# A change to a kernel

A Trainium2 kernel in Tile. Each change is traced through the code before it is run; then its result is given, and at the end why.

## The inputs

From the reference program:

~~~python
D_MODEL = 1024
BATCH = 1
SEQ = 256
DEPTH = 1
D_MIX = D_MODEL
HG_WIDTH = D_MIX // 2
HG_DK = 128
HG_DV = 128
HG_HEADS = HG_WIDTH // HG_DV
HG_CHUNK = 64
NSA_WIDTH = D_MIX - HG_WIDTH
NSA_DH = 64
NSA_HEADS = NSA_WIDTH // NSA_DH
NSA_KV_HEADS = 2
NSA_GROUP = NSA_HEADS // NSA_KV_HEADS
CMP_LEN = 32
CMP_STRIDE = 16
SLC_LEN = 64
SLC_TOPK = 16
WIN = 512
Q_BLOCK = 128
PLE_DIM = 256
PEER_HEADS = 8
PEER_NKEYS = 128
PEER_N = PEER_NKEYS * PEER_NKEYS
PEER_DKEY = 256
PEER_TOPK = 16
PEER_TOKEN_BLOCK = 128
EPS = 1e-6
KV_WIDTH = NSA_KV_HEADS * NSA_DH
SPLIT_SIZES = (HG_WIDTH, HG_WIDTH, HG_WIDTH, HG_WIDTH, NSA_WIDTH,
               KV_WIDTH, KV_WIDTH, KV_WIDTH, KV_WIDTH, KV_WIDTH, KV_WIDTH, 3 * NSA_HEADS)
SPLIT_POINTS = tuple(int(v) for v in np.cumsum(SPLIT_SIZES)[:-1])
D_IN = int(sum(SPLIT_SIZES))
DEPTH_2 = 2
SB_HEADS = 8
SB_HEAD_DIM = 64
SB_WIDTH = SB_HEADS * SB_HEAD_DIM
RET_HEADS = 4
RET_HEAD_DIM = 128
RET_WIDTH = RET_HEADS * RET_HEAD_DIM
def setup_inputs(seed=0):
    out = dict(first_inputs(seed))
    for name, value in second_inputs(seed + 1).items():
        if name != "x":
            out[name + "_2"] = value
    return out
def setup_inputs(seed=0):
    import zlib
    import numpy as np
    out = dict(_drawn_inputs(seed))
    spreads = {}
    factors = {'hg_lb_logits': 4.315,
     'hg_out_norm': 3.004,
     'nsa_q_norm': 2.741,
     'nsa_k_norm': 2.976,
     'ple_gate_norm': 8.0,
     'sb_q_gain_2': 8.0,
     'sb_k_gain_2': 8.0,
     'ret_out_gain_2': 7.243,
     'gla_b_alpha_2': 3.708,
     'gla_out_gain_2': 7.808,
     'ffn_norm_g_2': 3.412,
     'ffn_conv_b_2': 8.0}
    for name, (base, spread) in spreads.items():
        noise = np.random.default_rng([zlib.crc32(name.encode()), seed]).standard_normal(out[name].shape)
        drawn = base * np.exp(spread * noise) if base else spread * noise
        out[name] = __import__('jax').numpy.asarray(drawn.astype(out[name].dtype))
    for name, factor in factors.items():
        out[name] = (out[name] * factor).astype(out[name].dtype)
    return out
~~~

## The kernel

This version passes the check below. Parts that the changes do not touch are left out, as marked.

~~~python
import itertools
import math
from contextlib import ExitStack
import numpy as np
import concourse.bass as bass
import concourse.tile as tile
from concourse import mybir
F32 = mybir.dt.float32
F32R = mybir.dt.float32r
BF16 = mybir.dt.bfloat16
F16 = mybir.dt.float16
U32 = mybir.dt.uint32
# ... lines 13 to 15 left out
P = 128
T = 256
D = 1024
KT = 8
# ... lines 20 to 27 left out
for _n, _w in (("mix_norm", 8), ("out1", 8), ("ffn_norm", 8), ("ple_norm", 8), ("mix_g0", 8), ("mix_g1", 8),
               ("ffn_g0", 8), ("ffn_g1", 8), ("out_even", 8), ("out_odd", 8), ("nsa_q", 1), ("nsa_k", 3),
# ... lines 30 to 33 left out
CST = ["ident", "iota", "seg_ref", "seg_cum", "seg_rest", "after", "before", "ones"]
WSCALE = 2.0 ** 14
AHEAD = 3
class Kern:
    def __init__(self, ctx, nc, tc, A):
        self.nc, self.tc, self.A = nc, tc, A
# ... lines 40 to 43 left out
        self.xs = pool("xs")
# ... lines 45 to 48 left out
    def consts(self):
        nc, A = self.nc, self.A
# ... lines 51 to 54 left out
        for g in range(2):
            for th in range(2):
                cs = slice(g * 512, (g + 1) * 512)
                (nc.scalar if g else nc.sync).dma_start(self.h[:, th, cs], A["x"][:, th, cs])
# ... lines 59 to 65 left out
    def log_exp_tables(self):
        with ExitStack() as es:
            if self.last_act is not None:
# ... lines 69 to 81 left out
    def ps(self):
        return self.smp.tile([P, 512], F32, name="sm", tag="sm")
    def wload(self, src, cols=1024, lo_eng=None):
        self.ahead(AHEAD)
# ... lines 86 to 88 left out
    def ahead(self, n):
        while len(self.early) < n and self.feed:
            self.early.append(self.wload_now(*self.feed.pop(0)))
# ... lines 92 to 100 left out
    def load_early(self):
        A = self.A
        first = {"mix1": lambda: [A["w_in_m"][0, i] for i in range(2)], "peer": lambda: [A["peer_wq"][i] for i in range(2)],
                 "ple": lambda: [A["ple_proj"][i] for i in range(2)], "even": lambda: [A["even_in"][0, i] for i in range(2)],
                 "ffn0": lambda: [A["ffn_up"][0, 0, i] for i in range(2)], "ffn1": lambda: [A["ffn_up"][1, 0, i] for i in range(2)],
                 "odd": lambda: [A["odd_ga"], A["odd_in"][0, 0]]}
        if self.stage is not None:
            self.early = [self.wload_now(w, w.shape[-1], eng) for w, eng in zip(first[self.stage](), (self.nc.gpsimd, None))]
    def mm3(self, ps, a, b, start, stop):
        mm = self.nc.tensor.matmul
        mm(ps, a[0], b[0], start=start, stop=False)
        mm(ps, a[1], b[0], start=False, stop=False)
        mm(ps, a[0], b[1], start=False, stop=stop)
    def mm_chunk(self, accs, xs, w, ks, ncol, first, last, kb0=0):
        xh, xl = xs
        wh, wl = w
        for th in range(2):
            ts = slice(th * P, (th + 1) * P)
            for kk, k in enumerate(ks):
                cs = slice((kb0 + kk) * ncol, (kb0 + kk + 1) * ncol)
                self.mm3(accs[th], (xh[:, k, ts], xl[:, k, ts]), (wh[:, cs], wl[:, cs]),
                         first and kk == 0, last and kk == len(ks) - 1)
    def lin_m(self, xs, chunks, kbs, ncol, ahead_of_last=None):
        accs = [self.accum()[:, :ncol] for _ in range(2)]
        k = 0
        for c, (src, kb) in enumerate(zip(chunks, kbs)):
            w = self.wload(src, kb * ncol)
            if c == len(chunks) - 1 and ahead_of_last is not None:
                ahead_of_last()
            self.mm_chunk(accs, xs, w, range(k, k + kb), ncol, c == 0, c == len(chunks) - 1)
            k += kb
            self.tick()
        return accs
    def defer(self, chunks, fn):
        self.deferred.append([chunks, fn])
    def spread(self, gen, rate=1.0):
        self.spreading.append([gen, rate, 0.0])
    def tick(self):
        for d in self.deferred:
            d[0] -= 1
        ready = [d for d in self.deferred if d[0] <= 0]
        self.deferred = [d for d in self.deferred if d[0] > 0]
        for d in ready:
            d[1]()
        for g in list(self.spreading):
            g[2] += g[1]
            while g[2] >= 1.0:
                g[2] -= 1.0
                if next(g[0], self) is self:
                    self.spreading.remove(g)
                    break
    def flush(self):
        while self.deferred:
            self.tick()
# ... lines 155 to 160 stand in the diff
    def lin_s(self, xs, src, ps):
        self.lin_s_k(xs, self.wload(src), ps, range(KT))
    def lin_s_k(self, xs, w, ps, ks):
        xh, xl = xs
        wh, wl = w
        mm = self.nc.tensor.matmul
        for k in ks:
            cs = slice(k * P, (k + 1) * P)
            mm(ps, wh[:, cs], xh[:, k, :], start=k == 0, stop=False)
            mm(ps, wh[:, cs], xl[:, k, :], start=False, stop=False)
            mm(ps, wl[:, cs], xh[:, k, :], start=False, stop=k == KT - 1)
    def lin_s_pair(self, xs, srcs, pss):
        ws = [self.wload(src) for src in srcs]
        for ks in (range(4), range(4, 8)):
            for w, ps in zip(ws, pss):
                self.lin_s_k(xs, w, ps, ks)
    def new_xs(self):
        return [self.xs.tile([P, KT, T], F32R, name=n, tag=n) for n in ("xh", "xl")]
    def split(self, xs, k, ts, ps, gain):
        nc = self.nc
        xh, xl = xs[0][:, k, ts], xs[1][:, k, ts]
        if gain is None:
            nc.scalar.activation(xh, ps, AF.Copy)
            nc.vector.tensor_tensor(xl, ps, xh.bitcast(F32), op=ALU.subtract)
        else:
            g = self.v(gain, k)
            return [nc.scalar.activation(xh, ps, AF.Identity, scale=g),
                    nc.vector.scalar_tensor_tensor(xl, ps, g, xh.bitcast(F32), op0=ALU.mult, op1=ALU.subtract)]
    def diag(self, r, th):
        dg = self.small.tile([P, P], F32, name="diag", tag="diag", bufs=1)
        self.nc.vector.tensor_scalar(dg, self.c["ident"], r[:, th:th + 1], None, op0=ALU.mult)
        return dg
    def entry(self, g):
        nc = self.nc
        if self.next is None:
# ... lines 196 to 199 left out
        for k in range(4 * g, 4 * g + 4):
            ps = self.ps()
            for th in range(2):
                nc.tensor.transpose(ps[:, th * P:(th + 1) * P], self.h[:, th, k * P:(k + 1) * P], self.c["ident"])
            last = self.split(self.nx, k, slice(0, T), ps[:, :T], self.next)
# ... lines 205 to 213 left out
            nc.vector.tensor_tensor(s2, ss[:, :, 0], ss[:, :, 1], op=ALU.add)
            nc.vector.tensor_scalar(s2, s2, 1.0 / D, EPS, op0=ALU.mult, op1=ALU.add)
            nc.gpsimd.tensor_tensor(r, s2, self.mhalf.to_broadcast([P, 2]), op=ALU.pow)
            nc.vector.tensor_scalar(n, r, -1.0, None, op0=ALU.mult)
            self.rs = [r[:, th:th + 1] for th in range(2)]
            self.nrs = [n[:, th:th + 1] for th in range(2)]
            self.r2 = r
    def leave(self, th, g):
        if self.next is None:
            cs = slice(g * 512, (g + 1) * 512)
            self.nc.sync.dma_start(self.out[:, th, cs], self.h[:, th, cs])
    def rstd_rows(self, pool):
        nc = self.nc
        ones = pool.tile([P, P], F32, name="ones_sq")
        nc.gpsimd.memset(ones, 1.0)
        ps = self.ps()
        for th in range(2):
            nc.tensor.matmul(ps[:, th * P:(th + 1) * P], ones, self.diag(self.r2, th), start=True, stop=True)
        bc = pool.tile([P, T], F32, name="rstd_rows")
        nc.scalar.activation(bc, ps[:, :T], AF.Copy)
        return bc
    def add_h(self, acc, th, g, scale=None):
        hs = self.h[:, th, g * 512:(g + 1) * 512]
        if scale is None:
# ... lines 238 to 257 stand in the diff
                        self.entry(0)
                    self.mm_chunk(accs[g], xs, wc, (2 * cc, 2 * cc + 1), 512, n == 0 and c == 0, n == 1 and c == 1)
                    self.tick()
                if n == 1:
                    for th in range(2):
                        self.add_h(accs[g][th], th, g)
                        self.leave(th, g)
        self.entry(1)
    def head_rstd(self, src, n, d, p=P, tag="sq", scale=None):
        nc = self.nc
        sq = self.wk.tile([P, 512], F32, name="sq", tag=tag, bufs=2 if tag == "sq" else 1)
        nc.scalar.activation(sq[:p, :n * d], src, AF.Square, scale=1.0 if scale is None else scale)
        ss = self.small.tile([P, 16], F32, name="hss", tag="hss" + tag)
        nc.vector.tensor_reduce(ss[:p, :n], sq[:p, :n * d].rearrange("p (n d) -> p n d", n=n), axis=AX.X, op=ALU.add)
        r = self.small.tile([P, 16], F32, name="hrs", tag="hrs" + tag)
        nc.vector.tensor_scalar(ss[:p, :n], ss[:p, :n], 1.0 / d, EPS, op0=ALU.mult, op1=ALU.add)
        nc.gpsimd.tensor_tensor(r[:p, :n], ss[:p, :n], self.mhalf[:p].to_broadcast([p, n]), op=ALU.pow)
        return r[:p, :n]
    def sigmoid(self, out, src, neg):
        nc = self.nc
        nc.scalar.activation(out, src, AF.Exp, scale=neg)
        nc.scalar.activation(out, out, AF.Ln, bias=1.0)
        nc.scalar.activation(out, out, AF.Exp, scale=-1.0)
    def heads_T(self, acc, dst, th, gain):
        nc = self.nc
# ... lines 283 to 286 left out
        def rest():
            ps = self.ps()
            for j in range(4):
                nc.tensor.transpose(ps[:, j * P:(j + 1) * P], qn[:, j * P:(j + 1) * P], self.c["ident"])
            nc.scalar.activation(dst[:, :, th * P:(th + 1) * P], ps.rearrange("p (j t) -> p j t", j=4), AF.Identity, scale=gain)
        self.defer(2 + th, rest)
    def mix1(self):
        nc, tc, A = self.nc, self.tc, self.A
        xs = self.nx
        with ExitStack() as es:
            mp = es.enter_context(tc.tile_pool(name="mix1", bufs=1))
            wk = self.wk = es.enter_context(tc.tile_pool(name="mix1w", bufs=3))
# ... lines 299 to 304 left out
            mixed = mp.tile([P, 2, D], F32, name="mixed")
# ... lines 306 to 308 left out
            accs = self.lin_512(xs, A["w_in_m"], 0)
# ... lines 310 to 313 left out
            accs = self.lin_512(xs, A["w_in_m"], 1)
            for th in range(2):
# ... lines 316 to 322 left out
                def rest(th=th, kn=kn):
                    ps = self.ps()
                    for b in range(2):
                        nc.tensor.transpose(ps[:, b * P:(b + 1) * P], kn[:, b * P:(b + 1) * P], self.c["ident"])
# ... lines 327 to 329 left out
                self.defer(2 + th, rest)
# ... lines 331 to 359 left out
            self.spread(bnd)
# ... lines 361 to 371 left out
            next(comp)
            self.spread(comp)
            logf = mp.tile([P, 2, 512], F32, name="logf")
            key = mp.tile([P, 2, 512], F32, name="key")
            accs = self.lin_512(xs, A["w_in_m"], 2)
            self.finish(comp)
            self.finish(bnd)
            cps.close()
            hp_ = es.enter_context(tc.tile_pool(name="hg", bufs=1))
            nsa = self.nsa(wk, qT, kT, vsb, kcT, vblk, gates, bias, cbias, cmask, mixed)
            self.spread(nsa, 1.5)
# ... lines 383 to 389 left out
            qs = hp_.tile([P, 2, 512], F32, name="qs")
            accs = self.lin_512(xs, A["w_in_m"], 3)
            for th in range(2):
                sg = wk.tile([P, 512], F32, name="sg", tag="w512")
                self.sigmoid(sg, accs[th], self.nrs[th])
                nc.vector.scalar_tensor_tensor(qs[:, th], accs[th], self.rs[th], sg, op0=ALU.mult, op1=ALU.mult)
            E1 = hp_.tile([P, 4, T], F32, name="E1")
            E2 = hp_.tile([P, 4, T], F32, name="E2")
            E3 = hp_.tile([P, 4, T], F32, name="E3")
            kin = hp_.tile([P, 2, 512], F32, name="kin")
            dl = hp_.tile([P, 4, 4], F32, name="dl")
            def decays():
                for th in range(2):
                    ts = slice(th * P, (th + 1) * P)
                    for hp in range(2):
                        ps = self.ps()
                        for i in range(2):
                            h = 2 * hp + i
                            nc.tensor.matmul(ps[:, i * T:(i + 1) * T], logf[:, th, h * P:(h + 1) * P], seg, start=True, stop=True)
                        pv = ps.rearrange("p (h w t) -> p h w t", h=2, w=2)
                        hs = slice(2 * hp, 2 * hp + 2)
                        nc.scalar.activation(E1[:, hs, ts], pv[:, :, 0], AF.Exp)
                        nc.scalar.activation(E2[:, hs, ts], pv[:, :, 0], AF.Exp, scale=-1.0)
                        nc.scalar.activation(E3[:, hs, ts], pv[:, :, 1], AF.Exp)
                    yield
                    self.decayed_key(key, kin, E2, logf, th, ts)
                    nc.vector.tensor_copy(dl[:, :, 2 * th:2 * th + 2], E3[:, :, ts].rearrange("p h (c t) -> p h c t", c=2)[:, :, :, 63])
                    self.decayed_query(qs, th, ts, [E1, E3])
                    yield
            dec = decays()
            self.spread(dec)
            vh = hp_.tile([P, 2, 512], F32, name="vh")
            accs = self.lin_512(xs, A["w_in_m"], 4)
# ... lines 423 to 429 stand in the diff
                self.gate(logf[:, th], accs[th], th)
# ... lines 431 to 437 stand in the diff
        self.sigmoid(sg, acc, self.nrs[th])
        nc.vector.scalar_tensor_tensor(out, acc, self.rs[th], sg, op0=ALU.mult, op1=ALU.mult)
    def decayed_query(self, qs, th, ts, Es):
        nc = self.nc
        ps = self.ps()
        for h in range(4):
            nc.tensor.transpose(ps[:, h * P:(h + 1) * P], qs[:, th, h * P:(h + 1) * P], self.c["ident"])
        for E in Es:
            nc.vector.scalar_tensor_tensor(E[:, :, ts], ps.rearrange("p (h t) -> p h t", h=4), 128 ** -0.5, E[:, :, ts],
                                           op0=ALU.mult, op1=ALU.mult)
    def decayed_key(self, key, kin, E2, logd, th, ts):
        nc = self.nc
        ps = self.ps()
        nc.tensor.matmul(ps, self.c["seg_rest"], logd[:, th], start=True, stop=True)
        er = self.wk.tile([P, 512], F32, name="er", tag="w512")
        nc.scalar.activation(er, ps, AF.Exp)
        nc.gpsimd.tensor_tensor(kin[:, th], key[:, th], er, op=ALU.mult)
        ps = self.ps()
        for h in range(4):
            nc.tensor.transpose(ps[:, h * P:(h + 1) * P], key[:, th, h * P:(h + 1) * P], self.c["ident"])
        nc.vector.tensor_tensor(E2[:, :, ts], ps.rearrange("p (h t) -> p h t", h=4), E2[:, :, ts], op=ALU.mult)
    def compress(self, cp, accs, gates, w1, w2, pe, bmask, kcT, vblk):
        nc, wk = self.nc, self.wk
        X = cp.tile([P, 2, 2, 2, 16, 8], F32, name="cmpx")
        for th in range(2):
# ... lines 463 to 468 left out
            for a in range(4):
                nc.tensor.transpose(ps[:, a * P:(a + 1) * P], ct[:, a * P:(a + 1) * P], self.c["ident"])
            pv = ps.rearrange("p (k g n l u) -> p k g n l u", k=2, g=2, n=8, l=8)
            for kv in range(2):
                for hf in range(2):
                    for u in range(2):
                        pr = slice(u * 64, (u + 1) * 64)
# ... lines 476 to 478 left out
        ps = self.ps()
# ... lines 480 to 490 left out
        nc.scalar.activation(hu, hu, AF.Exp, scale=-2.0 * math.sqrt(2.0 / math.pi))
        nc.vector.tensor_scalar(hu, hu, 1.0, None, op0=ALU.add)
        nc.vector.reciprocal(hu, hu)
        hk = cp.tile([64, 2, 16], F32, name="hk")
        hv = cp.tile([64, 4, 2, 16], F32, name="hv")
        nc.gpsimd.memset(hk, 0.0)
        nc.gpsimd.memset(hv, 0.0)
        h4 = lambda t, kv: t[:, kv * 30:(kv + 1) * 30].rearrange("p (g n) -> p g n", g=2)
        nc.vector.tensor_tensor(hk[:, :, :15], h4(hx, 0), h4(hu, 0), op=ALU.mult)
        nc.vector.tensor_tensor(hv[:, :, :, :15], h4(hx, 1)[:, None].to_broadcast([64, 4, 2, 15]),
                                h4(hu, 1)[:, None].to_broadcast([64, 4, 2, 15]), op=ALU.mult)
        yield
        ps = self.ps()
        nc.tensor.matmul(ps[:32, :64], hk.rearrange("p g n -> p (g n)"), w2[:, 0, :], start=True, stop=True)
        r = self.head_rstd(ps[:32, :64], 1, 64, p=32)
        kc = wk.tile([32, 2, 64], F32, name="kc", tag="kc")
        nc.vector.tensor_scalar(kc, ps[:32, :64][:, None, :].to_broadcast([32, 2, 64]), r, None, op0=ALU.mult)
        ps = self.ps()
        nc.tensor.matmul(ps[:, :64], hv.rearrange("p j g n -> p (j g n)"), w2[:, 1, :], start=True, stop=True)
        nc.vector.tensor_tensor(vblk, ps[:, :64][:, None, :].to_broadcast([P, 8, 64]),
                                bmask[:, :, None].to_broadcast([P, 8, 64]), op=ALU.mult)
        yield
        ps = self.ps()
        nc.tensor.transpose(ps[:, :32], kc.rearrange("p u d -> p (u d)"), self.c["ident"][:32, :32])
        nc.gpsimd.memset(kcT, 0.0)
# ... lines 516 to 522 stand in the diff
        hb = 4 // nb
        S = []
        prev = None
        for c in range(3):
            th, r0 = c // 2, (c % 2) * 64
            s = pool.tile([P, W], F32, name=f"S{c}")
            for b in range(nb):
                ps = self.ps()
                for i in range(hb):
                    h = b * hb + i
                    nc.tensor.matmul(ps[:, i * dv:(i + 1) * dv], kin[r0:r0 + 64, th, h * P:(h + 1) * P],
                                     v[r0:r0 + 64, th, h * dv:(h + 1) * dv], start=True, stop=True)
                if prev is None:
                    nc.scalar.activation(s[:, b * 512:(b + 1) * 512], ps, AF.Copy)
                else:
                    for i in range(hb):
                        h = b * hb + i
                        nc.vector.scalar_tensor_tensor(s[:, h * dv:(h + 1) * dv], prev[:, h * dv:(h + 1) * dv],
                                                       dl[:, h, c:c + 1], ps[:, i * dv:(i + 1) * dv],
                                                       op0=ALU.mult, op1=ALU.add)
            prev = s
            S.append(s)
            yield
        aT = pool.tile([P, 2, 4, P], F32, name="aT")
        nc.gpsimd.memset(aT, 0.0)
        for th in range(2):
            ts = slice(th * P, (th + 1) * P)
            ps = self.ps()
            for h in range(4):
                nc.tensor.matmul(ps[:, h * P:(h + 1) * P], ke[:, h, ts], qe[:, h, ts], start=True, stop=True)
# ... lines 553 to 559 stand in the diff
                    cs = slice(i * dv, (i + 1) * dv)
                    chunks = [c for c in (2 * th, 2 * th + 1) if c > 0]
                    nc.tensor.matmul(ps[:, cs], aT[:, th, h, :], v[:, th, h * dv:(h + 1) * dv], start=True, stop=False,
                                     skip_group_check=True)
                    for c in chunks:
                        r0 = (c % 2) * 64
                        nc.tensor.matmul(ps[r0:r0 + 64, cs], qi[:, h, c * 64:(c + 1) * 64], S[c - 1][:, h * dv:(h + 1) * dv],
                                         start=False, stop=c == chunks[-1], skip_group_check=True)
                r = self.head_rstd(ps, hb, dv)
# ... lines 569 to 574 stand in the diff
        v4 = lambda t: t.rearrange("p (h d) -> p h d", d=64)
        rss, ocss, outs = {}, {}, {}
        def compressed(th):
            ts = slice(th * P, (th + 1) * P)
            sc = wk.tile([P, 8, 16], F32, name="sc", tag="sc")
            ps = self.ps()
            for j in range(4):
                nc.tensor.matmul(ps[:, j * 32:(j + 1) * 32], qT[:, j, ts], kcT.rearrange("p g n -> p (g n)"), start=True, stop=True)
            nc.vector.tensor_tensor(sc, ps[:, :P].rearrange("p (h n) -> p h n", h=8), cbias[:, th], op=ALU.add)
            mx = self.small.tile([P, 8], F32, name="cmx", tag="cmx")
            nc.vector.tensor_reduce(mx, sc, axis=AX.X, op=ALU.max)
            nc.vector.tensor_tensor(sc, sc, mx[:, :, None].to_broadcast([P, 8, 16]), op=ALU.subtract)
            nc.scalar.activation(sc, sc, AF.Exp)
            nc.vector.tensor_tensor(sc, sc, cmask[:, th][:, None, :].to_broadcast([P, 8, 16]), op=ALU.mult)
            rs = rss[th] = self.small.tile([P, 3, 8], F32, name="rs", tag="rs")
            nc.vector.tensor_reduce(rs[:, 0], sc, axis=AX.X, op=ALU.add)
            nc.vector.tensor_scalar(rs[:, 0], rs[:, 0], 1e-30, None, op0=ALU.max)
            yield
            ps = self.ps()
            nc.tensor.transpose(ps[:, :P], sc.rearrange("p h n -> p (h n)"), self.c["ident"])
            scT = wk.tile([P, P], F32, name="scT", tag="scT")
            nc.scalar.activation(scT, ps[:, :P], AF.Copy)
            yield
            oc = self.ps()
            nc.tensor.matmul(oc, scT, vblk.rearrange("p h d -> p (h d)"), start=True, stop=True)
# ... lines 600 to 602 left out
        def head(th, s):
            ts = slice(th * P, (th + 1) * P)
            nk = (th + 1) * P
            b0 = 0 if th == 0 else P
            nb = th + 1
            q4, i = s // 4, s % 4
            j, g = s // 2, s % 2
            pr = slice(g * 64, (g + 1) * 64)
# ... lines 611 to 625 left out
            for b in range(2):
                for kb in range(nb):
                    nc.tensor.transpose(pt[:, (b * nb + kb) * P:(b * nb + kb + 1) * P], p[:, b, kb * P:(kb + 1) * P],
                                        self.c["ident"])
            pf = pT[:, :, :nb, :]
            pi = pt[:, :2 * nb * P].rearrange("p (b k t) -> p b k t", b=2, k=nb)
# ... lines 632 to 639 left out
            for b in range(2):
                for kb in range(nb):
                    nc.tensor.matmul(o[:, (b * 4 + i) * 64:(b * 4 + i + 1) * 64], pT[:, b, kb, :], vsb[:, kb, b, g, :],
                                     start=kb == 0, stop=kb == nb - 1)
            if i == 3:
                ocs = ocss[th]
                hs = slice(4 * q4, 4 * q4 + 4)
# ... lines 647 to 657 left out
            if s == 7:
                r = self.head_rstd(ocs, 8, 64, tag="n512")
                nc.vector.tensor_tensor(v4(mixed[:, th, 512:]), v4(ocs), r[:, :, None].to_broadcast([P, 8, 64]), op=ALU.mult)
# ... lines 661 to 663 left out
    def pipelined(self, starts):
        live = []
        starts = list(starts)
        while starts or live:
            if starts:
                live.append(starts.pop(0))
            live = [g for g in live if next(g, self) is not self]
            yield
    def peer(self):
        nc, tc, A = self.nc, self.tc, self.A
        xs = self.nx
        HB = 64
# ... lines 676 to 679 left out
        with ExitStack() as es:
# ... lines 681 to 683 left out
            xn = [pp.tile([P, KT, T], F32R, name=n) for n in ("xnh", "xnl")]
            sT = pp.tile([P, 2, T], F32, name="sT")
            wp = pp.tile([P, 2, T], F16, name="wp")
            G = [(g1p.tile([P, HB, T], F32, name="G1"), 0)]
# ... lines 688 to 694 left out
            with ExitStack() as es2:
                sp = es2.enter_context(tc.tile_pool(name="sel", bufs=1))
                gen = self.select(sp, xs, xn, sT, wp)
                next(gen)
                self.run(gen, HB, up)
            g2p = es.enter_context(tc.tile_pool(name="g2", bufs=1))
            G += [(self.xs.tile([P, KT, T], F32, name=n, tag=n), HB + 8 * i) for i, n in enumerate(("xh", "xl"))]
            G.append((g2p.tile([P, HB - 16, T], F32, name="G2"), HB + 16))
# ... lines 703 to 706 left out
            def down(b):
                g = hidden(b)
                wh, wl = ring[0][:, b % KT, :], ring[1][:, b % KT, :]
                nc.scalar.activation(wh, g, AF.Copy)
                nc.vector.tensor_tensor(wl, g, wh.bitcast(F32), op=ALU.subtract)
                held.append(((wh, wl), self.wload(A["peer_v"][b]), b == 0))
# ... lines 713 to 717 left out
    def mm_rows(self, acc, held, last, scale=None):
        if last:
            self.load_early()
        for g in range(2):
            for th in range(2):
                ts, ds = slice(th * P, (th + 1) * P), slice(g * 512, (g + 1) * 512)
                if last and g == 1 and th == 1:
                    self.entry(0)
                for i, ((ah, al), (wh, wl), first) in enumerate(held):
                    self.mm3(acc[th][g], (ah[:, ts], al[:, ts]), (wh[:, ds], wl[:, ds]), first, last and i == len(held) - 1)
# ... lines 728 to 733 left out
    def run(self, gen, n, step):
        total = next(gen)
        done = 0
        for i in range(n):
            step(i)
            while done < total * (i + 1) / n:
                w = next(gen, None)
                if w is None:
                    break
                done += w
        for _ in gen:
            pass
    def select(self, sp, xs, xn, sT, wp):
        nc, A = self.nc, self.A
# ... lines 748 to 752 left out
        def top16(row, val, idx):
            for r in range(2):
                e = slice(r * 8, (r + 1) * 8)
# ... lines 756 to 765 left out
        for q4 in range(4):
            qT = sp.tile([P, 4, T], F32, name="pqT", tag="pqT", bufs=1)
            for i in range(2):
# ... lines 769 to 776 left out
                for j in range(2):
                    self.lin_s(xs, w[j], acc[:, j * T:(j + 1) * T])
                    next(todo, None)
# ... lines 780 to 801 left out
        for th in range(2):
# ... lines 803 to 821 left out
            for c in range(2):
                for q in range(4):
                    hs = slice(2 * q, 2 * q + 2)
# ... lines 825 to 838 left out
        for th in range(2):
# ... lines 840 to 847 left out
            for i in range(3):
                nc.tensor.transpose(ps[:, i * P:(i + 1) * P], out3[:, i, :], self.c["ident"])
            ts = slice(th * P, (th + 1) * P)
            nc.scalar.activation(sT[:, :, ts], ps[:, :2 * P].rearrange("p (i t) -> p i t", i=2), AF.Copy)
            rest = sp.tile([P, P], F32, name="rest")
            nc.scalar.activation(wp[:, 0, ts], ps[:, 2 * P:3 * P], AF.Copy, scale=WSCALE)
            nc.vector.scalar_tensor_tensor(rest, ps[:, 2 * P:3 * P], WSCALE, wp[:, 0, ts], op0=ALU.mult, op1=ALU.subtract)
            nc.scalar.activation(wp[:, 1, ts], rest, AF.Copy)
            yield 1
    def combine(self, ohp, sT, wp, G, half):
# ... lines 858 to 860 left out
        for t8 in range(T // 8):
            ps = self.ps()
            for q in range(2):
                t0 = t8 * 8 + q * NT
                a = ohp.tile([P, NT, 64], F16, name="oha", tag="oha")
                nc.vector.tensor_tensor(a, self.c["iota"][:, None, half * 64:(half + 1) * 64].to_broadcast([P, NT, 64]),
# ... lines 867 to 883 left out
        nc, A = self.nc, self.A
# ... lines 885 to 896 left out
    def ple(self):
        nc, tc, A = self.nc, self.tc, self.A
        with tc.tile_pool(name="ple", bufs=1) as pool, tc.tile_pool(name="plew", bufs=2) as wk:
            pp = self.ple_proj(pool)
            xs = self.nx
            def ahead():
                self.load_early()
                self.entry(0)
            for g in range(2):
                accs = self.lin_512(xs, A["ple_gate"], g, ahead if g else None)
                for th in range(2):
                    sg = wk.tile([P, 512], F32, name="psg", tag="psg")
                    self.last_act = nc.scalar.activation(sg, accs[th], AF.Sigmoid, scale=self.rs[th])
                    cs = slice(g * 512, (g + 1) * 512)
                    nc.vector.tensor_tensor(sg, sg, pp[:, th, cs], op=ALU.mult)
                    nc.vector.tensor_tensor(self.h[:, th, cs], self.h[:, th, cs], sg, op=ALU.add)
                    self.leave(th, g)
            self.entry(1)
    def even(self):
        nc, tc, A = self.nc, self.tc, self.A
        self.log_exp_tables()
        xs = self.nx
        W = A["even_in"]
        with ExitStack() as es:
            mp = es.enter_context(tc.tile_pool(name="even", bufs=1))
            wk = self.wk = es.enter_context(tc.tile_pool(name="evenw", bufs=3))
# ... lines 923 to 927 left out
            mixed = mp.tile([P, 2, D], F32, name="mixed2")
# ... lines 929 to 932 left out
            for i, (dst, gn) in enumerate(((qT, qg), (kT, self.v("sb_k")))):
                accs = self.lin_512(xs, W, i)
# ... lines 935 to 937 left out
            accs = self.lin_512(xs, W, 2)
# ... lines 939 to 941 left out
            stick = self.stick(wk, qT, kT, vs, mixed)
            self.spread(stick, 1.0)
            rT = [mp.tile([P, 4, T], F32, name=n) for n in ("rqT", "rkT")]
            for i in range(2):
                accs = self.lin_512(xs, W, 3 + i)
                for th in range(2):
                    a3 = accs[th].rearrange("p (h u d) -> p h u d", h=4, u=2)
                    t1 = wk.tile([P, 512], F32, name="rt1", tag="w512")
                    t2 = wk.tile([P, 4, 2, 64], F32, name="rt2", tag="w512b", bufs=2)
                    nc.vector.scalar_tensor_tensor(t1.rearrange("p (h d) -> p h d", h=4),
                                                   accs[th].rearrange("p (h d) -> p h d", h=4), self.rs[th],
                                                   rope[:, th, 0][:, None, :].to_broadcast([P, 4, P]), op0=ALU.mult, op1=ALU.mult)
                    sn = rope[:, th, 1].rearrange("p (u d) -> p u d", u=2)
                    for u in range(2):
                        nc.vector.scalar_tensor_tensor(t2[:, :, u, :], a3[:, :, 1 - u, :], self.rs[th],
                                                       sn[:, u][:, None, :].to_broadcast([P, 4, 64]), op0=ALU.mult, op1=ALU.mult)
                    nc.gpsimd.tensor_tensor(t1, t1, t2.rearrange("p h u d -> p (h u d)"), op=ALU.add)
                    def rest(i=i, th=th, t1=t1):
                        ps = self.ps()
                        for h in range(4):
                            nc.tensor.transpose(ps[:, h * P:(h + 1) * P], t1[:, h * P:(h + 1) * P], self.c["ident"])
                        nc.scalar.activation(rT[i][:, :, th * P:(th + 1) * P], ps.rearrange("p (h t) -> p h t", h=4), AF.Copy)
                    self.defer(1 + th, rest)
            vr = mp.tile([P, 2, 512], F32, name="rvs")
            accs = self.lin_512(xs, W, 5)
            for th in range(2):
                nc.scalar.activation(vr[:, th], accs[th], AF.Identity, scale=self.rs[th])
            self.flush()
# ... lines 970 to 980 stand in the diff
        def head(h):
            sT = wk.tile([P, 384], F32, name="rsT", tag="rsT")
            ps = self.ps()
            nc.tensor.matmul(ps[:, :T], rT[1][:, h, :P], rT[0][:, h, :], start=True, stop=True)
            nc.tensor.matmul(ps[:, T:384], rT[1][:, h, P:], rT[0][:, h, P:], start=True, stop=True)
            nc.vector.tensor_tensor(sT, ps[:, :384], decay[:, h], op=ALU.mult)
            yield
            if h == 0:
                o.extend(self.ps() for _ in range(2))
            hs = slice(h * P, (h + 1) * P)
            nc.tensor.matmul(o[0][:, hs], sT[:, :P], vr[:, 0, hs], start=True, stop=True)
            nc.tensor.matmul(o[1][:, hs], sT[:, P:T], vr[:, 0, hs], start=True, stop=False)
            nc.tensor.matmul(o[1][:, hs], sT[:, T:384], vr[:, 1, hs], start=False, stop=True)
        yield from self.pipelined(head(h) for h in range(4))
        v4 = lambda t: t.rearrange("p (h d) -> p h d", h=4)
        for th in range(2):
            r = self.head_rstd(o[th], 4, P)
            nc.vector.tensor_tensor(v4(mixed[:, th, 512:]), v4(o[th]), r[:, :, None].to_broadcast([P, 4, P]), op=ALU.mult)
            yield
        for th in range(2):
            nc.vector.tensor_tensor(mixed[:, th, 512:], mixed[:, th, 512:], sg[:, th], op=ALU.mult)
    def stick(self, wk, qT, kT, vs, mixed):
        nc = self.nc
        dg = lambda t: t.rearrange("p (c t) -> p c t", c=3)[:, 0:3:2, :]
        mk = self.c["before"][:, None, :].to_broadcast([P, 2, P])
        outs = {}
        def head(h):
            q4, i = h // 4, h % 4
            j, pr = h // 2, slice((h % 2) * 64, (h % 2) * 64 + 64)
# ... lines 1010 to 1024 left out
            nc.tensor.matmul(sfx[:, :P], self.c["after"], l1[:, :P], start=True, stop=True)
            nc.tensor.matmul(sfx[:, P:T], self.c["after"], l1[:, P:T], start=True, stop=False)
            nc.tensor.matmul(sfx[:, P:T], self.c["ones"], l1[:, T:384], start=False, stop=True)
            nc.tensor.matmul(sfx[:, T:384], self.c["after"], l1[:, T:384], start=True, stop=True)
# ... lines 1029 to 1037 left out
            hs = slice(h * 64, (h + 1) * 64)
# ... lines 1039 to 1041 left out
            if i == 3:
                nc.scalar.activation(mixed[:, :, q4 * T:(q4 + 1) * T], o.rearrange("p (u c) -> p u c", u=2), AF.Copy)
        yield from self.pipelined(head(h) for h in range(8))
    def odd(self):
        nc, tc, A = self.nc, self.tc, self.A
        self.log_exp_tables()
        xs = self.nx
        xh, xl = xs
        with ExitStack() as es:
            mp = es.enter_context(tc.tile_pool(name="odd", bufs=1))
            wk = self.wk = es.enter_context(tc.tile_pool(name="oddw", bufs=3))
# ... lines 1053 to 1055 left out
            mixed = mp.tile([P, 2, D], F32, name="mixed3")
            wh, wl = self.wload(A["odd_ga"], 128)
            ga = self.ps()
            for k in range(KT):
                cs = slice(k * 16, (k + 1) * 16)
                mm = nc.tensor.matmul
                mm(ga[:16, :T], wh[:, cs], xh[:, k, :], start=k == 0, stop=False)
                mm(ga[:16, :T], wh[:, cs], xl[:, k, :], start=False, stop=False)
                mm(ga[:16, :T], wl[:, cs], xh[:, k, :], start=False, stop=k == KT - 1)
# ... lines 1065 to 1078 left out
            accs = self.lin_512(xs, A["odd_in"], 0)
# ... lines 1080 to 1082 left out
            accs = self.lin_512(xs, A["odd_in"], 1)
            for th in range(2):
                nc.scalar.activation(qs[:, th], accs[th], AF.Identity, scale=self.rs[th])
            E1 = mp.tile([P, 4, T], F32, name="gE1")
            E2 = mp.tile([P, 4, T], F32, name="gE2")
            kin = mp.tile([P, 2, 512], F32, name="gkin")
            dl = mp.tile([P, 4, 4], F32, name="gdl")
            def decays():
                for th in range(2):
                    ts = slice(th * P, (th + 1) * P)
                    ps = self.ps()
                    for h in range(4):
                        nc.tensor.matmul(ps[:, h * P:(h + 1) * P], la[:, th, h * P:(h + 1) * P], self.c["seg_cum"], start=True, stop=True)
                    pv = ps.rearrange("p (h t) -> p h t", h=4)
                    nc.scalar.activation(E1[:, :, ts], pv, AF.Exp)
                    nc.scalar.activation(E2[:, :, ts], pv, AF.Exp, scale=-1.0)
                    yield
                    self.decayed_key(key, kin, E2, la, th, ts)
                    nc.vector.tensor_copy(dl[:, :, 2 * th:2 * th + 2], E1[:, :, ts].rearrange("p h (c t) -> p h c t", c=2)[:, :, :, 63])
                    yield
                    self.decayed_query(qs, th, ts, [E1])
                    yield
            dec = decays()
            self.spread(dec)
            v = mp.tile([P, 2, D], F32, name="gv")
            for g in range(2):
                accs = self.lin_512(xs, A["odd_in"], 2 + g)
# ... lines 1110 to 1128 stand in the diff
        LAG = 2
        with tc.tile_pool(name=f"ffn{l}", bufs=LAG + 2) as wk, tc.tile_pool(name=f"ffnc{l}", bufs=1) as fc:
            act = {}
            held = []
            for f in range(NF + LAG):
                if f < NF:
                    if f == 0:
                        u, v = [self.accum()[:, :T] for _ in range(2)]
                        self.lin_s_pair(xs, [A["ffn_up"][l, f, i] for i in range(2)], (u, v))
                        rows = self.rstd_rows(fc)
                    else:
                        ps = self.ps()
                        u, v = ps[:, :T], ps[:, T:]
                        self.lin_s(xs, A["ffn_up"][l, f, 0], u)
                        self.lin_s(xs, A["ffn_up"][l, f, 1], v)
                    w = lambda j: self.v(f"cw{l}", 3 * f + j)
                    un = wk.tile([P, T], F32, name="un", tag="un")
                    nc.vector.tensor_tensor(un, u, rows, op=ALU.mult)
                    u = un
                    y = wk.tile([P, T], F32, name="y", tag="y")
                    nc.scalar.activation(y, u, AF.Identity, scale=w(2), bias=self.v(f"cb{l}", f))
                    nc.vector.scalar_tensor_tensor(y[:, 1:], u[:, :T - 1], w(1), y[:, 1:], op0=ALU.mult, op1=ALU.add)
                    nc.vector.scalar_tensor_tensor(y[:, 2:], u[:, :T - 2], w(0), y[:, 2:], op0=ALU.mult, op1=ALU.add)
                    self.last_act = nc.scalar.activation(y, y, AF.Silu)
# ... lines 1153 to 1160 left out
                if b >= 0:
# ... lines 1162 to 1164 left out
                    held.append(((ah, al), self.wload(A["ffn_down"][l, b]), b == 0))
# ... lines 1166 to 1170 left out
def body(nc, tc, A, out, stages=STAGES):
    with ExitStack() as ctx:
        k = Kern(ctx, nc, tc, A)
        k.out = out
        k.stage, k.next = stages[0], GAIN[stages[0]]
# ... lines 1176 to 1178 left out
        for i, s in enumerate(stages):
            k.stage = stages[i + 1] if i + 1 < len(stages) else None
            k.next = GAIN.get(k.stage)
# ... lines 1182 to 1193 left out
def _constants():
# ... lines 1195 to 1200 left out
    mats = {"ident": s == t, "ones": np.ones((P, P)), "seg_ref": cum.astype(f) - ref.astype(f), "seg_cum": cum,
# ... lines 1202 to 1204 left out
    def nb(tt, nk):
        d = (np.arange(tt, tt + P)[:, None] - np.arange(nk)[None, :]).astype(f)
        return np.where(d[:, None] >= 0, -slopes[None, :, None] * d[:, None], f(NEG))
    nsa = np.concatenate([nb(0, P), nb(P, T)], 2)
# ... lines 1209 to 1224 left out
    th = lambda a: a.reshape(2, P, *a.shape[1:]).swapaxes(0, 1)
    return {"cmat": cmat, "nsa_bias": nsa, "cmp_bias": th(cb), "cmp_mask": th(cm), "cmp_bm": bm, "decay": decay, "rope": th(rope)}
def prepare(I):
    r = {}
    th = lambda a: a.reshape(2, P, *a.shape[1:]).swapaxes(0, 1)
# ... lines 1230 to 1233 left out
    hq, hf, hi, hg, nq, kc, vc, ks, vs, kw, vw, ng = np.split(w, cut, axis=1)
# ... lines 1235 to 1237 left out
    r["w_in_c"] = np.concatenate([kc, vc, ng], 1).reshape(KT, P, 280).transpose(1, 0, 2).reshape(P, KT * 280)
# ... lines 1239 to 1244 left out
    r["w_out_m"] = _m(np.concatenate([wo[:512], nsa_rows(wo[512:])], 0))
    r["peer_wq"] = _s(I["peer_wq"][0])
    r["peer_keys"] = I["peer_keys"][0].reshape(16, P, P).transpose(2, 0, 1)
    r["peer_u"] = I["peer_u"][0].reshape(P, P, KT, P).transpose(0, 3, 2, 1).reshape(P, P, D)
# ... lines 1249 to 1252 left out
    r["even_out"] = _m(I["even_w_out_2"][0])
    wi = I["odd_w_in_2"][0]
    gq, gk, gv, gr, ga = np.split(wi, [512, 1024, 2048, 3072], axis=1)
    r["odd_in"] = _m(np.concatenate([gk, gq, gv, gr], 1))
    r["odd_ga"] = ga.reshape(KT, P, 16).transpose(1, 0, 2).reshape(P, 128)
    r["walpha"] = np.concatenate([I["gla_w_alpha_2"][0], I["gla_b_alpha_2"]], 0)
    r["odd_out"] = _m(I["odd_w_out_2"][0])
# ... lines 1260 to 1264 left out
    vecs = {"mix_norm": I["mix_norm"][0], "out1": np.concatenate([I["hg_out_norm"][0], nsa_rows(I["nsa_out_norm"][0])[:, 0]]),
# ... lines 1266 to 1268 left out
            "out_even": np.concatenate([one] + [I["ret_out_gain_2"][0]] * 4),
            "out_odd": np.concatenate([I["gla_out_gain_2"][0]] * 4),
# ... lines 1271 to 1279 left out
def kernel(**inputs):
# ... lines 1281 to 1284 left out
    A = {n: nc.dram_tensor(f"in_{n}", a.shape, F32, kind="ExternalInput").ap() for n, a in arrays.items()}
# ... lines 1286 to 1290 left out
~~~

## The check

Each version is built for the chip and then run in the instruction-level simulator with its race detector on. The run must end, and the outputs must be finite and agree with the reference within bounds. A version can fail by a data race, a semaphore race, a deadlock, NaN or inf, wrong values, a read of memory that it has not written, or a refusal by the build. The simulator fills memory that was never written with NaN and refuses most reads of bytes that still belong to an earlier tile. Tile gives a tile its slot at its first write; tiles of one tag take their slots in the order in which the code first writes them, while other ready work may be reordered; a deadlock over slots is found when the kernel is built. The race detector takes semaphore waits and drains, with what follows from them, as order. Queue order serves between TensorE's matmuls and transposes, except in the row-tile case below; on another engine it does not order a compute instruction's write after an earlier compute instruction's read, whatever the distance. It also counts as data races, when nothing orders them, two engines on one PSUM bank and 32-partition quadrant, reads included; two matmuls from different row tiles of one tiling mode into one bank and quadrant; and two Pool instructions in which different Q7 cores both read or both write the same 16 partitions, the cores being counted from each operand's start partition. A wait on an engine's compute instruction covers its earlier compute instructions. Most reads of SBUF or PSUM bytes last written under another tensor's name are refused, padding included.

## Change 1, to the kernel above

~~~diff
--- before.py
+++ after.py
@@ -155,6 +155,8 @@
     def finish(self, gen):
         for _ in gen:
             pass
+        self.unspread(gen)
+    def unspread(self, gen):
         self.spreading = [g for g in self.spreading if g[0] is not gen]
     def lin_512(self, xs, w, g, ahead_of_last=None):
         return self.lin_m(xs, [w[g, c] for c in range(4)], [2] * 4, 512, ahead_of_last)
@@ -238,20 +240,23 @@
             self.nc.vector.tensor_tensor(hs, acc, hs, op=ALU.add)
         else:
             self.nc.vector.scalar_tensor_tensor(hs, acc, scale, hs, op0=ALU.mult, op1=ALU.add)
-    def proj_out(self, pool, mixed, w, gain, first, rest=None):
-        xs = [pool.tile([P, KT, T], F32R, name=n) for n in ("mxh", "mxl")]
+    def proj_operand(self, pool):
+        return [pool.tile([P, KT, T], F32R, name=n) for n in ("mxh", "mxl")]
+    def proj_half(self, xs, mixed, half, gain):
+        for k in range(4 * half, 4 * half + 4):
+            ps = self.ps()
+            for th in range(2):
+                self.nc.tensor.transpose(ps[:, th * P:(th + 1) * P], mixed[:, th, k * P:(k + 1) * P], self.c["ident"])
+            self.split(xs, k, slice(0, T), ps[:, :T], gain)
+    def proj_out(self, xs, mixed, w, gain, rest):
         accs = [[self.accum() for _ in range(2)] for _ in range(2)]
-        for n, half in enumerate((first, 1 - first)):
-            if n == 1 and rest is not None:
+        for n in range(2):
+            if n == 1:
                 self.finish(rest)
-            for k in range(4 * half, 4 * half + 4):
-                ps = self.ps()
-                for th in range(2):
-                    self.nc.tensor.transpose(ps[:, th * P:(th + 1) * P], mixed[:, th, k * P:(k + 1) * P], self.c["ident"])
-                self.split(xs, k, slice(0, T), ps[:, :T], gain)
+                self.proj_half(xs, mixed, 1, gain)
             for g in range(2):
                 for c in range(2):
-                    cc = 2 * half + c
+                    cc = 2 * n + c
                     wc = self.wload(w[g, cc])
                     if n == 1 and g == 1 and c == 1:
                         self.load_early()
@@ -423,7 +428,7 @@
             for th in range(2):
                 nc.scalar.activation(vh[:, th], accs[th], AF.Identity, scale=self.rs[th])
             self.finish(dec)
-            rec = self.recurrence(hp_, E1, E2, E3, kin, vh, dl, 128, [mixed[:, th, :512] for th in range(2)])
+            rec = self.recurrence(hp_, E1, E2, E3, kin, vh, dl, 128, [mixed[:, th, :512] for th in range(2)], [])
             self.spread(rec, 3.0)
             accs = self.lin_512(xs, A["w_in_m"], 5)
             for th in range(2):
@@ -431,7 +436,9 @@
             self.finish(rec)
             for th in range(2):
                 nc.vector.tensor_tensor(mixed[:, th, :512], mixed[:, th, :512], logf[:, th], op=ALU.mult)
-            self.proj_out(mp, mixed, A["w_out_m"], "out1", 0, nsa)
+            px = self.proj_operand(mp)
+            self.proj_half(px, mixed, 0, "out1")
+            self.proj_out(px, mixed, A["w_out_m"], "out1", nsa)
     def gate(self, out, acc, th):
         nc = self.nc
         sg = self.wk.tile([P, 512], F32, name="gsg", tag="w512")
@@ -516,7 +523,7 @@
         for g in range(2):
             pr = slice(g * 64, (g + 1) * 64)
             nc.scalar.activation(kcT[pr, g], ps[pr, g * 16:(g + 1) * 16], AF.Identity, scale=self.v("nsa_k", 0)[pr])
-    def recurrence(self, pool, qe, ke, qi, kin, v, dl, dv, out):
+    def recurrence(self, pool, qe, ke, qi, kin, v, dl, dv, out, done):
         nc = self.nc
         W = 4 * dv
         nb = W // 512
@@ -553,7 +560,8 @@
             nc.vector.copy_predicated(aT[:, th], self.c["seg_cum"].bitcast(U32)[:, None, :].to_broadcast([P, 4, P]),
                                       ps.rearrange("p (h t) -> p h t", h=4))
             yield
-            for b in range(nb):
+        for b in range(nb):
+            for th in range(2):
                 ps = self.ps()
                 for i in range(hb):
                     h = b * hb + i
@@ -569,6 +577,8 @@
                 nc.vector.tensor_tensor(out[th][:, b * 512:(b + 1) * 512].rearrange("p (h d) -> p h d", h=hb),
                                         ps.rearrange("p (h d) -> p h d", h=hb),
                                         r[:, :, None].to_broadcast([P, hb, dv]), op=ALU.mult)
+                if th == 1:
+                    done.append(b)
                 yield
     def nsa(self, wk, qT, kT, vsb, kcT, vblk, gates, bias, cbias, cmask, mixed):
         nc = self.nc
@@ -970,11 +980,14 @@
             sg = mp.tile([P, 2, 512], F32, name="rsg")
             ret = self.retention(wk, rT, vr, decay, sg, mixed)
             self.spread(ret, 1.0)
-            accs = self.lin_512(xs, W, 6)
+            px = self.proj_operand(mp)
+            def ahead():
+                self.finish(stick)
+                self.proj_half(px, mixed, 0, "out_even")
+            accs = self.lin_512(xs, W, 6, ahead)
             for th in range(2):
                 self.gate(sg[:, th], accs[th], th)
-            self.finish(stick)
-            self.proj_out(mp, mixed, A["even_out"], "out_even", 0, ret)
+            self.proj_out(px, mixed, A["even_out"], "out_even", ret)
     def retention(self, wk, rT, vr, decay, sg, mixed):
         nc = self.nc
         o = []
@@ -1110,19 +1123,32 @@
                 for th in range(2):
                     nc.scalar.activation(v[:, th, g * 512:(g + 1) * 512], accs[th], AF.Identity, scale=self.rs[th])
             self.finish(dec)
-            rec = self.recurrence(mp, E1, E2, E1, kin, v, dl, 256, [mixed[:, th] for th in range(2)])
-            self.spread(rec, 1.0)
+            done = []
+            rec = self.recurrence(mp, E1, E2, E1, kin, v, dl, 256, [mixed[:, th] for th in range(2)], done)
+            self.spread(rec, 1.6)
             sg = mp.tile([P, 2, D], F32, name="osg")
+            px = self.proj_operand(mp)
+            def gated():
+                for g in range(2):
+                    while g not in done:
+                        next(rec)
+                        yield
+                    cs = slice(g * 512, (g + 1) * 512)
+                    for th in range(2):
+                        nc.vector.tensor_tensor(mixed[:, th, cs], mixed[:, th, cs], sg[:, th, cs], op=ALU.mult)
+                    yield g
+            rest = gated()
+            def ahead():
+                self.unspread(rec)
+                while next(rest) != 0:
+                    pass
+                self.spread(rest)
+                self.proj_half(px, mixed, 0, "out_odd")
             for g in range(2):
-                accs = self.lin_512(xs, A["odd_in"], 4 + g)
+                accs = self.lin_512(xs, A["odd_in"], 4 + g, ahead if g else None)
                 for th in range(2):
                     self.gate(sg[:, th, g * 512:(g + 1) * 512], accs[th], th)
-            self.finish(rec)
-            for g in range(2):
-                cs = slice(g * 512, (g + 1) * 512)
-                for th in range(2):
-                    nc.vector.tensor_tensor(mixed[:, th, cs], mixed[:, th, cs], sg[:, th, cs], op=ALU.mult)
-            self.proj_out(mp, mixed, A["odd_out"], "out_odd", 0)
+            self.proj_out(px, mixed, A["odd_out"], "out_odd", rest)
     def ffn(self, l):
         nc, tc, A = self.nc, self.tc, self.A
         xs = self.nx
~~~

### Trace

1. The hunks, in order.
   - `finish` is split. `unspread(gen)` now drops a generator from `self.spreading`.
   - `proj_out` is split into `proj_operand` (tiles `mxh`, `mxl`), `proj_half` (four `ps` tiles with transposes and `split`) and a `proj_out` that runs weight halves 0 and 1 and finishes `rest` before half 1.
   - mix1: `recurrence` gets a throwaway list, and `proj_half(px, mixed, 0, "out1")` is called before `proj_out`.
   - `recurrence`: the output loop becomes `b` outer and `th` inner, outside the aT loop, and `done.append(b)` follows th 1.
   - even: `ahead` finishes `stick` and runs `proj_half` before the last chunk of projection 6.
   - odd: the spread rate of `rec` goes from 1.0 to 1.6. A generator `gated` multiplies `mixed` by `sg` per half. `ahead` is called in the last chunk of projection 5 and puts `rest` on the spread list.

2. `unspread` and `finish`. The filter `g[0] is not gen` is the old line, moved. A `tick` in progress iterates `list(self.spreading)`, and `ahead` is called from `lin_m` outside `tick`, so no iteration is disturbed. This closes.

3. `proj_half` against the old body. The transposes go to `ps[:, 0:256]` and the split writes `xs[0][:, k]` and `xs[1][:, k]` for k 0..3 or 4..7. `mm_chunk` in `proj_out` takes k = 2cc and 2cc+1 with cc = 2n + c. For n = 0 that is k 0..3, and for n = 1 it is k 4..7. The halves match their writers. The `start` flag still falls on n == 0 and c == 0 for each g. Operands keep their dtypes and engines.

4. mix1. Here dv = 128, W = 512, nb = 1 and hb = 4. With b outer, the single b covers th 0 and th 1. `self.finish(rec)` precedes the multiply with `logf`, and the multiply precedes `proj_half(px, mixed, 0, "out1")`. Half 0 reads columns 0..511, written by rec. Half 1 reads columns 512.., written by `nsa`, and `self.finish(rest)` with rest = nsa comes first. The order matches the old one, apart from the output loop of `recurrence` (step 5) and the allocation of accumulators after half 0. This holds.

5. `recurrence` reordering. Does an output trip with th = 0 need anything from aT th = 1? No. Each trip reads `aT[:, th]`, S and `v`, all issued by then. `aT` and S are bufs=1 tiles with distinct names, so they stay live. For dv = 256, nb = 2 and hb = 2, the yields are 3 from the S loop, 2 from the aT loop and 4 from the output loop, 9 in all. `done` gets 0 in the 7th `next` (3 + 2 + 2) and 1 in the 9th. The 10th `next` exhausts the generator.

6. even. `ahead` runs after the wload of the last chunk, before its `mm_chunk`. `stick` writes `mixed[:, :, 0:512]`, and `self.finish(stick)` comes before `proj_half` reads those columns. `ret` is suspended with its `o` tiles possibly open in tag "sm". In the old order the same four `ps` tiles were taken while `ret` was open, after 4 ticks instead of 3. Is `sg` read by `ret` before `gate` writes it? `ret` reads `sg` only after four pipelined heads (five steps, since head 3 starts in step 4 and ends in step 5) and two yields for the norm. By the gate only 4 ticks of rate 1.0 have passed, so the read falls later, in `proj_out`. The slot count of "sm" is in a left-out line, but the pressure is not visibly greater. This closes on the printed lines.

7. odd, first facts. `lin_m` calls `self.tick()` once per chunk, after `mm_chunk`, and `lin_512` has 4 chunks. `dec` has been finished, so `rec` is the one spread generator shown. `self.spread(rec, 1.6)` starts with fraction 0. Running the ticks by hand:
   - g = 0, ticks 1 to 4: sums 1.6, 3.2, 4.8, 6.4, so 1, 3, 4 and 6 nexts done.
   - Then `gate` writes `sg[:, th, 0:512]` for both th.
   - g = 1, tick 5: sum 8.0, so 8 nexts (or 7 if rounding fell short; the accumulated fraction is slightly above). `done` holds 0 after the 7th.
   - g = 1, tick 6: sum 9.6, so 9 nexts. `done` = [0, 1].
   - g = 1, tick 7: sum 11.2. The 10th next returns the sentinel, and `rec` is removed from the list.

8. odd, `ahead` at chunk c = 3 of g = 1. `unspread(rec)` finds nothing. `next(rest)` enters `gated` with g = 0: `while g not in done` is false, so the multiply of `mixed[:, th, 0:512]` by `sg[:, th, 0:512]` is issued. Its `sg` half was written by `gate` after projection 4. It yields 0 and the loop ends. `self.spread(rest)` adds it with rate 1.0. `proj_half` reads the gated columns 0..511. This half is sound.

9. The next event is tick 8, at the end of the same chunk, still inside `lin_m`. Its fraction becomes 1.0, so `next(rest)` runs. Is `gated` held back for g = 1? The only guard is `while g not in done`, and step 7 gives `done` = [0, 1]. So the loop body does not run, and `nc.vector.tensor_tensor(mixed[:, th, cs], mixed[:, th, cs], sg[:, th, cs], op=ALU.mult)` with cs = 512..1023 is issued for both th at once.

10. Who has written `sg[:, :, 512:1024]` by then? `sg` is `mp.tile([P, 2, D], F32, name="osg")`, written only by `self.gate(sg[:, th, g * 512:(g + 1) * 512], ...)`. The g = 0 call wrote columns 0..511. The g = 1 call stands after `accs = self.lin_512(...)` returns, which is after tick 8. No memset covers the tile. The guard counts recurrence progress and says nothing of the gate. Tile orders accesses as the code issues them, so the multiply is a read without a writer and the later gate becomes a write after that read. At the old rate 1.0, seven ticks would have given seven nexts, and tick 8 would only have advanced `rec`; at 1.6 the count has passed that point.

11. Remaining place: `self.finish(rest)` in `proj_out` drains `gated`, which is then at or past its last yield. It adds no second multiply, so nothing repairs the early one.

12. Weighing. mix1 and even close on the printed lines. The odd stage issues, on every schedule, a VectorE multiply that reads the second half of `osg` before its gate writes it. The bytes are either never written or left from an earlier tile. The version is expected to fail at that read; NaN in the output would be only its consequence.

Verdict before the run: it reads memory that it has not written, or goes out of bounds (chance of passing: 4 in 100).

### Result

The version read memory that it had not written, or went out of bounds.

~~~text
RuntimeError: Attempt to read data for sbuf tensor osg_15428 (id: 2191) accessed memory that's potentially conflicting with
  - mxh_12493 (line 244, 
~~~

## Trying a fix

Steps 9 and 10 name the fault: the refused tensor `osg_15428` is `sg`, its second half still bytes of `mxh_12493` from line 244; the message is cut there. `rest` must join the spread list only after both gates, which keeps the early half and later ticks.

~~~diff
--- before.py
+++ after.py
@@ -1143,5 +1143,4 @@
                 while next(rest) != 0:
                     pass
-                self.spread(rest)
                 self.proj_half(px, mixed, 0, "out_odd")
             for g in range(2):
@@ -1149,4 +1148,5 @@
                 for th in range(2):
                     self.gate(sg[:, th, g * 512:(g + 1) * 512], accs[th], th)
+            self.spread(rest)
             self.proj_out(px, mixed, A["odd_out"], "out_odd", rest)
     def ffn(self, l):
~~~

Tick 8 now finds no generator of the odd stage. The second multiply comes with the first tick of `proj_out`, after both gates and before `finish(rest)` and half 1. No tile or slot is added. In even, `ret` reads `sg` only at its eighth next, after the gates. The build already got past slot allocation. What remains is a race or a wrong value that the refused read hid. Chance of passing: 91 in 100.

The patched version passed the check.

The run confirms that, with `self.spread(rest)` after both gates, the version passes, the even stage included; the patched version was not run on a chip. The patch cures the fault: the multiply of half 1 now has its writer before it. It gives up only that multiply in tick 8, which was the fault itself; the early half 0 and the ticks in `proj_out` stay. Moving `self.spread(rest)` is one way to do this; a guard in `gated` that also waits for the gates would be another, which was not run.

## Why change 1 failed

The deciding rule comes from the code: `done` counts recurrence blocks and says nothing of the gate. Before the change, the multiplies stood after both gate calls, which protected them whatever the spread rate.

A chip would be harmed: half 1 of `mixed` would be scaled by stale bytes, since the dependency follows the code's order.

The trace in hindsight. Steps 9 and 10 decided it, on the tick count of step 7, which recounts correctly. The nine yields of step 5 and the seven calls at rate 1.0 in step 10 also hold. Step 12 left open whether the bytes were never written or belonged to an earlier tile; the message settles it as an earlier tile's. The printed part of the message names no columns; that the second half was read follows from steps 7 to 10. Step 6 rested partly on the left-out slot count of tag "sm". The patched version keeps that even-stage code, so its check settles that doubt. The run showed no second fault.

To carry over. When a consumer is moved into a generator advanced by ticks, check that each operand it reads has its writer issued first, here `sg` as well as `mixed`. A guard, the place where the generator is spread, or a count of the ticks up to each producer can show this; in the patch the guard covers `mixed` and the place covers `sg`.
